# A change to a kernel

A Trainium2 kernel in raw Bass for eight cores. Each change is traced through the code before it is run; then its result is given, and at the end why.

## The inputs

From the reference program:

~~~python
D_MODEL = 1024
BATCH = 16
SEQ = 2048
DEPTH = 2
N_EVEN = (DEPTH + 1) // 2
N_ODD = DEPTH // 2
D_FF = 2816
RMS_EPS = 1e-6
LN_EPS = 1e-5
MIX_WIDTH = D_MODEL
CONV_CH = MIX_WIDTH // 2
CONV_TAPS = 31
SSM_WIDTH = MIX_WIDTH - CONV_CH
SSM_GROUP = 16
SSM_GROUPS = SSM_WIDTH // SSM_GROUP
SSM_STATE = 64
DT_MIN = 1e-3
DT_MAX = 1e-1
IN_WIDTH = 2 * CONV_CH + SSM_WIDTH
N_HEADS = 8
HEAD_DIM = D_MODEL // N_HEADS
MOBA_BLOCK = 256
MOBA_TOPK = 3
Q_CHUNK = 8
kernel_name = "hybrid_conv_s5_moba_macaron"
def setup_inputs(seed: int = 0) -> dict:
    key = jax.random.key(seed)
    ks = jax.random.split(key, 26)
    f32 = jnp.float32
    def nrm(k, shape, scale):
        return jax.random.normal(k, shape, f32) * scale
    x = nrm(ks[0], (BATCH, SEQ, D_MODEL), 1.0)
    ffn_norm = 1.0 + nrm(ks[1], (DEPTH, 2, D_MODEL), 0.02)
    ffn_w1 = nrm(ks[2], (DEPTH, 2, D_MODEL, D_FF), D_MODEL ** -0.5)
    ffn_w3 = nrm(ks[3], (DEPTH, 2, D_MODEL, D_FF), D_MODEL ** -0.5)
    ffn_w2 = nrm(ks[4], (DEPTH, 2, D_FF, D_MODEL), D_FF ** -0.5)
    mix_norm = 1.0 + nrm(ks[5], (DEPTH, D_MODEL), 0.02)
    ab_w_in = nrm(ks[6], (N_EVEN, D_MODEL, IN_WIDTH), D_MODEL ** -0.5)
    conv_w = nrm(ks[7], (N_EVEN, CONV_TAPS, CONV_CH), CONV_TAPS ** -0.5)
    conv_b = nrm(ks[8], (N_EVEN, CONV_CH), 0.02)
    conv_ln_g = 1.0 + nrm(ks[9], (N_EVEN, CONV_CH), 0.02)
    conv_ln_b = nrm(ks[10], (N_EVEN, CONV_CH), 0.02)
    n_idx = jnp.arange(SSM_STATE, dtype=f32)
    ssm_a_re = -0.5 + nrm(ks[11], (N_EVEN, SSM_GROUPS, SSM_STATE), 0.01)
    ssm_a_im = math.pi * n_idx + nrm(ks[12], (N_EVEN, SSM_GROUPS, SSM_STATE), 0.01)
    ssm_b_re = nrm(ks[13], (N_EVEN, SSM_GROUPS, SSM_STATE, SSM_GROUP), (2 * SSM_GROUP) ** -0.5)
    ssm_b_im = nrm(ks[14], (N_EVEN, SSM_GROUPS, SSM_STATE, SSM_GROUP), (2 * SSM_GROUP) ** -0.5)
    ssm_c_re = nrm(ks[15], (N_EVEN, SSM_GROUPS, SSM_GROUP, SSM_STATE), (2 * SSM_STATE) ** -0.5)
    ssm_c_im = nrm(ks[16], (N_EVEN, SSM_GROUPS, SSM_GROUP, SSM_STATE), (2 * SSM_STATE) ** -0.5)
    ssm_d = nrm(ks[17], (N_EVEN, SSM_WIDTH), 1.0)
    ssm_log_dt = jax.random.uniform(ks[18], (N_EVEN, SSM_GROUPS), f32,
                                    minval=math.log(DT_MIN), maxval=math.log(DT_MAX))
    ssm_glu_w = nrm(ks[19], (N_EVEN, SSM_WIDTH, SSM_WIDTH), SSM_WIDTH ** -0.5)
    ssm_glu_b = nrm(ks[20], (N_EVEN, SSM_WIDTH), 0.02)
    ab_w_out = nrm(ks[21], (N_EVEN, MIX_WIDTH, D_MODEL), MIX_WIDTH ** -0.5)
    attn_w_qkv = nrm(ks[22], (N_ODD, D_MODEL, 3 * N_HEADS * HEAD_DIM), D_MODEL ** -0.5)
    attn_w_o = nrm(ks[23], (N_ODD, N_HEADS * HEAD_DIM, D_MODEL), (N_HEADS * HEAD_DIM) ** -0.5)
    final_norm = 1.0 + nrm(ks[24], (D_MODEL,), 0.02)
    return {"x": x, "ffn_norm": ffn_norm, "ffn_w1": ffn_w1, "ffn_w3": ffn_w3, "ffn_w2": ffn_w2,
            "mix_norm": mix_norm, "ab_w_in": ab_w_in, "conv_w": conv_w, "conv_b": conv_b,
            "conv_ln_g": conv_ln_g, "conv_ln_b": conv_ln_b, "ssm_a_re": ssm_a_re,
            "ssm_a_im": ssm_a_im, "ssm_b_re": ssm_b_re, "ssm_b_im": ssm_b_im,
            "ssm_c_re": ssm_c_re, "ssm_c_im": ssm_c_im, "ssm_d": ssm_d,
            "ssm_log_dt": ssm_log_dt, "ssm_glu_w": ssm_glu_w, "ssm_glu_b": ssm_glu_b,
            "ab_w_out": ab_w_out, "attn_w_qkv": attn_w_qkv, "attn_w_o": attn_w_o,
            "final_norm": final_norm}
~~~

## The kernel

This version passes the check below. Parts that the changes do not touch are left out, as marked.

~~~python
import numpy as np
import concourse.bass as bass
import concourse.mybir as mybir
from concourse.bass_utils import run_bass_kernel_spmd
F32 = mybir.dt.float32
BF16 = mybir.dt.bfloat16
AF = mybir.ActivationFunctionType
ALU = mybir.AluOpType
AX = mybir.AxisListType
D = 1024
KC = 8
FF = 2816
# ... lines 13 to 15 left out
TT = 512
# ... lines 17 to 19 left out
class Buf:
    __slots__ = ("name", "w", "r", "dsem", "dcnt", "lo", "hi", "ov")
    placed = []
    def __init__(self, name, lo=None, nbytes=0):
        self.name = name
        self.w = None
        self.r = {}
        self.dsem = {}
        self.dcnt = {}
        self.ov = [self]
        self.lo, self.hi = lo, None
        if lo is not None:
            self.hi = lo + nbytes
            for o in Buf.placed:
                if o.lo < self.hi and self.lo < o.hi:
                    self.ov.append(o)
                    o.ov.append(self)
            Buf.placed.append(self)
# ... lines 38 to 46 left out
    def activation(self, func=None, **kw):
        self.func = func
class Sched:
# ... lines 50 to 55 left out
        self.pr = {k: [] for k in self.eng}
        self.pw = {k: [] for k in self.eng}
# ... lines 58 to 69 left out
        for b0 in writes:
# ... lines 71 to 86 left out
    def op(self, eng, fn, reads=(), writes=(), signal=True):
        if eng == "act":
            self.table(fn)
        self._wait(eng, self._deps(reads, writes))
        ins = fn(self.eng[eng])
        self.ninst += 1
        self.pr[eng].extend(reads)
        self.pw[eng].extend(writes)
        if signal:
            own = self.sem[eng]
            self.cnt[eng] += 1
            ins.then_inc(own, 1)
            v = self.cnt[eng]
            for b in self.pr[eng]:
                b.r[own] = v
            for b in self.pw[eng]:
                b.w = (own, v)
                b.r = {}
            self.pr[eng] = []
            self.pw[eng] = []
        return ins
    def dma(self, q, out, in_, reads=(), writes=()):
        self._wait(q, self._deps(reads, writes))
        owner = writes[0] if writes else reads[0]
        kind = "sw" if q == "pool" else "hw"
        if kind not in owner.dsem:
            owner.dsem[kind] = self.nc.alloc_semaphore("d%d" % self.nds)
            owner.dcnt[kind] = 0
            self.nds += 1
            self.dbufs.append((owner, kind))
        owner.dcnt[kind] += 1
        sem = owner.dsem[kind]
        self.eng[q].dma_start(out=out, in_=in_).then_inc(sem, 16)
        self.ninst += 1
        tag = (sem, 16 * owner.dcnt[kind])
        for b in reads:
            b.r[tag[0]] = tag[1]
        for b in writes:
            b.w = tag
            b.r = {}
# ... lines 127 to 133 left out
    def barrier(self):
        for k in self.eng:
            assert not self.pr[k] and not self.pw[k], "unsignalled ops pending on " + k
        for k in self.eng:
            deps = {self.sem[o]: self.cnt[o] for o in self.eng if o != k and self.cnt[o] > 0}
            for b, kind in self.dbufs:
                deps[b.dsem[kind]] = 16 * b.dcnt[kind]
# ... lines 141 to 149 left out
class Arena:
# ... lines 151 to 155 left out
    def alloc(self, shape, dtype, at=None):
        esz = 2 if dtype == BF16 else 4
        n = int(np.prod(shape[1:]))
        nb = n * esz
        off = self.off if at is None else at
        off = (off + 31) // 32 * 32
        assert off + nb <= self.nbytes, ("arena overflow", off, nb, self.nbytes)
        if at is None:
            self.off = off + nb
        ap = self.t[0:shape[0], off // 2:(off + nb) // 2]
        if dtype != BF16:
            ap = ap.bitcast(dtype)
        if len(shape) == 3:
            ap = ap.rearrange("p (a b) -> p a b", a=shape[1])
        elif len(shape) == 4:
            ap = ap.rearrange("p (a b c) -> p a b c", a=shape[1], b=shape[2])
        elif len(shape) == 5:
            ap = ap.rearrange("p (a b c d) -> p a b c d", a=shape[1], b=shape[2], c=shape[3])
        return ap
def build_program(stages=("ffn00", "mix0", "ffn01", "ffn10", "mix1", "ffn11", "final"), nseq=NSEQ, debug=False):
    nc = bass.Bass("TRN2", target_bir_lowering=False)
    Buf.placed = []
    S = Sched(nc)
# ... lines 179 to 186 left out
    def din(name, shape, dt=F32):
        return nc.dram_tensor(name, list(shape), dt, kind="ExternalInput").ap()
    xT_d = din("xT", [NSEQ, D, L])
    gains_d = din("gains", [128, 7 * KC])
    w1_d = din("w1", [4, D, FF])
    w3_d = din("w3", [4, D, FF])
    w2_d = din("w2", [4, FF, D])
    outT_d = nc.dram_tensor("outT", [NSEQ, D, L], F32, kind="ExternalOutput").ap()
    A = Arena(nc, 207 * 1024)
    xT = A.alloc([128, KC, L], F32)
    gains = A.alloc([128, 7, KC], F32)
    ones_bf = A.alloc([128, 128], BF16)
    epsc = A.alloc([128, 1], F32)
# ... lines 200 to 206 stand in the diff
    rstd = A.alloc([128, TT], F32)
    A.off = (A.off + 31) // 32 * 32
    O_SIL = A.off
    sil = [A.alloc([128, TT], BF16) for _ in range(2)]
    A.off = (A.off + 31) // 32 * 32
    base_off = A.off
    hT = A.alloc([128, KC, 1024], BF16)
    G = A.alloc([128, FC, 1024], BF16)
    NS13 = 3
# ... lines 216 to 218 left out
    PSALL = nc.alloc_psum_tensor("ps", [128, 8 * TT], F32)
    PS = [PSALL[:, i * TT:(i + 1) * TT] for i in range(8)]
    PSB = [Buf("ps%d" % i) for i in range(8)]
    XB = [[Buf("x%d_%d" % (k, b)) for b in range(L // TT)] for k in range(KC)]
    O_H, O_G, O_W13, O_W2 = base_off, base_off + 16 * 1024, base_off + 60 * 1024, base_off + 84 * 1024
    HB = [[Buf("h%d_%d" % (k, t), O_H + 2048 * k + 1024 * t, 1024) for t in range(2)] for k in range(KC)]
# ... lines 225 to 244 left out
    def load_w2(fi, j):
        src = w2_d[fi].rearrange("(fc p) d -> p fc d", p=128)
        S.dma("pool", w2s[:, 2 * j:2 * j + 2], src[:, 2 * j:2 * j + 2], writes=[W2B[j]])
    def rmsnorm_tile(gidx, t0, ntt, dstT, dstB, inplace=False):
        for tt in range(ntt):
            blk = (t0 + tt * TT) // TT
            ps = PS[6]
# ... lines 252 to 275 left out
    def ffn_tile(fi, gidx, t0, do_pre=True, hook=None):
# ... lines 277 to 282 left out
        for fg in range(FC // 2):
            slot, sb = slots.pop(fg)
            for fh in range(2):
                fc = fg * 2 + fh
                for tt in range(2):
                    pa = (pcount % 2) * 2
# ... lines 289 to 295 left out
                    sl = sil[pcount % 2]
# ... lines 297 to 306 left out
        for dc in range(KC):
# ... lines 308 to 322 left out
    def ffn_chain(jobs, last_hook=None, pre=True):
# ... lines 324 to 330 left out
    RB = base_off
    KB = 1024
    def R(off_kb, shape, dt):
        return A.alloc(shape, dt, at=RB + int(off_kb * KB))
    I32 = mybir.dt.int32
    win_d = din("w_in", [D, 1536])
    wout_d = din("w_out", [D, D])
    gluw_d = din("glu_w", [512, 512])
    chk_d = din("chk", [128, 4 * 32])
    glub_d = din("glub", [128, 4])
    sp1_d = din("sp1", [128, 3 * 16])
    sp2_d = din("sp2", [128, 4 * 256])
    cws_d = din("cws", [128, 32 * 40])
    ident_d = din("ident", [128, 128])
    bmask_d = din("bmask", [128, 128])
    delta_d = din("delta", [128, 16])
    blk_d = din("blk", [128, 128])
    scr_t = nc.dram_tensor("scr_t", [128, 32 * 640], BF16, kind="Internal").ap()
    scr_wb = nc.dram_tensor("scr_wb", [128, 4 * 32 * 64], BF16, kind="Internal").ap()
# ... lines 350 to 356 stand in the diff
    S.dma("sp", chk.rearrange("p a b -> p (a b)"), chk_d, writes=[M0CB])
# ... lines 358 to 364 stand in the diff
        size = int(np.prod(shape[1:])) * (2 if dt == BF16 else 4)
        assert size % nb == 0 and lo % 32 == 0
        return ap, [Buf("%s%d" % (name, i), lo + i * (size // nb), size // nb) for i in range(nb)]
    class Arr:
        def __init__(self, ap, b):
            self.ap, self.b = ap, b
        def __getitem__(self, k):
            return Arr(self.ap[k], self.b)
        def v(self, f):
            return Arr(f(self.ap), self.b)
    def ssm_prep(spaces):
        free = [list(x) for x in spaces]
        def T(shape, dt=F32):
            n = -(-int(np.prod(shape[1:])) * (4 if dt != BF16 else 2) // 32) * 32
            for sp_ in free:
                if sp_[1] >= n:
                    lo = sp_[0]
                    sp_[0] += n
                    sp_[1] -= n
                    return Arr(A.alloc(shape, dt, at=lo), Buf("prep", lo, n))
            raise AssertionError("no room in prep for %d" % n)
        jobs = []
        def op(eng, f, reads, write):
            jobs.append(lambda: S.op(eng, f, reads=[r.b for r in reads], writes=[write.b]))
        def tt(o, a, b, alu, eng="dve"):
            op(eng, lambda e: e.tensor_tensor(out=o.ap, in0=a.ap, in1=b.ap, op=alu), [a, b], o)
        def ts(o, a, s1, s2, op0, op1=None):
            if op1 is None:
                op("dve", lambda e: e.tensor_scalar(out=o.ap, in0=a.ap, scalar1=s1, scalar2=None, op0=op0), [a], o)
            else:
                op("dve", lambda e: e.tensor_scalar(out=o.ap, in0=a.ap, scalar1=s1, scalar2=s2, op0=op0, op1=op1), [a], o)
        def act(o, a, func, scale=1.0):
            op("act", lambda e: e.activation(out=o.ap, in_=a.ap, func=func, scale=scale), [a], o)
        def cp(o, a, eng="dve"):
            op(eng, lambda e: e.tensor_copy(out=o.ap, in_=a.ap), [a], o)
        def load(q, o, src):
            jobs.append(lambda: S.dma(q, o.ap, src, writes=[o.b]))
        MUL, ADD, SUB = ALU.mult, ALU.add, ALU.subtract
# ... lines 403 to 416 left out
        sh = [128, 16]
        dt_, mag, ang, t1, t2, cosv, sinv = [T(sh) for _ in range(7)]
# ... lines 419 to 434 left out
        pr, pi_ = T([128, 17, 16]), T([128, 17, 16])
# ... lines 436 to 440 left out
        for n in (1, 2, 4, 8):
            br = pr[:, n].v(lambda a: a.unsqueeze(1).to_broadcast([128, n, 16]))
            bi = pi_[:, n].v(lambda a: a.unsqueeze(1).to_broadcast([128, n, 16]))
            u1, u2 = s1[:, 0:n], s2[:, 0:n]
            lo, hi = slice(1, n + 1), slice(n + 1, 2 * n + 1)
# ... lines 446 to 451 left out
        ir, ii = T([128, 8, 16]), T([128, 8, 16])
        tt(s1, pr[:, 1:9], pr[:, 1:9], MUL)
        tt(s2, pi_[:, 1:9], pi_[:, 1:9], MUL)
        tt(s1, s1, s2, ADD)
        op("dve", lambda e: e.reciprocal(out=s2.ap, in_=s1.ap), [s1], s2)
        tt(ir, pr[:, 1:9], s2, MUL)
        tt(ii, pi_[:, 1:9], s2, MUL)
        ts(ii, ii, -1.0, None, MUL)
        rr, ri = T([128, 16, 16]), T([128, 16, 16])
# ... lines 461 to 471 stand in the diff
        tt(den, den, t1, ADD)
        op("dve", lambda e: e.reciprocal(out=t2.ap, in_=den.ap), [den], t2)
        ts(nr, pr[:, 1], -1.0, None, ADD)
        tt(t1, nr, are, MUL)
        tt(den, pi_[:, 1], aim, MUL)
        tt(t1, t1, den, ADD)
        tt(qre, t1, t2, MUL)
        tt(t1, pi_[:, 1], are, MUL)
        tt(den, nr, aim, MUL)
# ... lines 481 to 490 left out
        tt(Bim, w1_, w2_, ADD)
        big1, big2 = T([128, 4, 16, 16]), T([128, 4, 16, 16])
        Cr, Ci = T([128, 4, 16, 16]), T([128, 4, 16, 16])
        Br, Bi = T([128, 4, 16, 16]), T([128, 4, 16, 16])
        Mr, Mi = T([128, 4, 8, 16]), T([128, 4, 8, 16])
        Cb = T([128, 4, 4, 128], BF16).v(lambda a: a.rearrange("p (o q) g m -> p o q g m", o=2))
        Bb = T([128, 2, 4, 256], BF16)
        wbo = T([128, 2, 2, 8, 64], BF16).v(lambda a: a.rearrange("p q o (a g) n -> p q o a g n", a=2))
        tpo = T([128, 2, 8, 128], BF16).v(lambda a: a.rearrange("p m (a g) n -> p m a g n", a=2))
# ... lines 500 to 505 stand in the diff
            def bp(x):
                return x.v(lambda a: a.rearrange("p k g -> p g k").unsqueeze(3).to_broadcast([128, 4, n, 16]))
            b1, b2 = big1[:, :, 0:n], big2[:, :, 0:n]
            tt(b1, bx(xr), bp(pr_), MUL)
            tt(b2, bx(xi), bp(pi2), MUL)
            tt(o_r, b1, b2, SUB)
            tt(b1, bx(xr), bp(pi2), MUL)
            tt(b2, bx(xi), bp(pr_), MUL)
            if neg:
                op("dve", lambda e: e.scalar_tensor_tensor(out=o_i.ap, in0=b1.ap, scalar=-1.0, in1=b2.ap, op0=MUL, op1=SUB), [b1, b2], o_i)
            else:
                tt(o_i, b1, b2, ADD)
        for g4 in range(4):
            gs = slice(g4 * 4, g4 * 4 + 4)
            cmul(Cr, Ci, cre[:, gs], cim[:, gs], pr[:, 1:17, gs], pi_[:, 1:17, gs], 16, True)
            cmul(Br, Bi, Bre[:, gs], Bim[:, gs], rr[:, :, gs], ri[:, :, gs], 16, False)
            cmul(Mr, Mi, Bre[:, gs], Bim[:, gs], ir[:, :, gs], ii[:, :, gs], 8, False)
            for o, src in ((0, Cr), (1, Ci)):
# ... lines 524 to 530 stand in the diff
                    for gl in range(4):
                        S.op("pe", lambda e, gh=gh, gl=gl, ps=ps: e.matmul(
                            ps[:, gl * 64:(gl + 1) * 64], Bb.ap[64 * gh:64 * gh + 64, o, gl, 128 * q:128 * q + 128],
                            identS.ap[64 * gh:64 * gh + 64, 64 * gh:64 * gh + 64], start=True, stop=True),
                            reads=[Bb.b, identS.b], writes=[psb], signal=(gl == 3))
                    S.op("dve", lambda e, gh=gh, ps=ps: e.tensor_copy(out=wbo.ap[:, q, o, gh], in_=ps[:, 0:256].rearrange("p (b c) -> p b c", b=4)),
                         reads=[psb], writes=[wbo.b])
            for o in range(2):
# ... lines 539 to 541 left out
            def toep(m, gh, g4=g4):
                ps = PS[7]
# ... lines 544 to 550 left out
                dst = tpo.ap[:, m, gh]
# ... lines 552 to 567 left out
            for gg in range(8):
                o_ = tco[gg % 2]
                tt(o_.v(lambda a: a.rearrange("p (k h) -> p k h", h=16)), cwt[:, gg].v(lambda a: a.unsqueeze(2).to_broadcast([128, 40, 16])),
                   deltaS.v(lambda a: a.unsqueeze(1).to_broadcast([128, 40, 16])), MUL, "pool")
                jobs.append(lambda o_=o_, g=g4 * 8 + gg, ct=g4: S.dma("sp", scr_t3[:, g, :], o_.ap, reads=[o_.b], writes=[STB[ct]]))
        return jobs
    win, WINB = place("win", 60, [128, 3, KC, 512], BF16, 3)
    h2b, _hb = place("h2b", 16, [128, KC, 1024], BF16, 16)
# ... lines 576 to 599 stand in the diff
    var, VARB = place("var", (O_RSTD - RB) / 1024.0 + 1, [128, 256], F32, 1)
    def m0_head():
        rmsnorm_tile(4, 0, 2, hT, HB)
        src = win_d.rearrange("(kc p) f -> p kc f", p=128)
        for i, c in enumerate((2, 0, 1)):
            S.dma("pool", win[:, i], src[:, :, c * 512:(c + 1) * 512], writes=[WINB[i]])
    def norm_parts(gidx, blk, dstT, dstB, tt_):
        sl = slice(blk * TT, (blk + 1) * TT)
# ... lines 608 to 623 left out
    def mixer0(s):
        S.dma("sp", wbS.rearrange("p f q o a g n -> p (f q o a g n)"), scr_wb, reads=[SWB], writes=WBB)
        def load_t(ct):
            S.dma("sp", Tt[ct][0].rearrange("p g m n -> p (g m n)"), scr_t[:, 5120 * ct:5120 * (ct + 1)], reads=[STB[ct]], writes=Tt[ct][1])
        load_t(0)
        pcu = [0]
        def proj(pi, wi, ct, tb):
            src, sb = (hT, HB) if tb < 2 else (h2b, H2B)
# ... lines 632 to 643 left out
        def c_in(k, ct, dst, b):
            S.dma("sp", dst[:, ct * 8:ct * 8 + 8].rearrange("p g c -> p (g c)"), scr_x[k][ct].rearrange("i (h g) c -> (i h) (g c)", g=8),
                  reads=[SXB[k][ct]], writes=b[ct * 8:ct * 8 + 8])
        def c_out(k, ct, src, b):
            S.dma("sp", scr_x[k][ct].rearrange("j (h g) c -> (j h) (g c)", g=8), src[:, ct * 8:ct * 8 + 8].rearrange("p g c -> p (g c)"),
                  reads=b[ct * 8:ct * 8 + 8], writes=[SXB[k][ct]])
        def t_in(k, ct, dst, b):
            S.dma("sp", dst[:, ct], scr_x[k][ct].rearrange("j p c -> p j c"), reads=[SXB[k][ct]], writes=[b[ct]])
        pca = [0]
        def ag_unit(ct, tb):
            pa = (pca[0] % 2) * 2
            pca[0] += 1
# ... lines 656 to 702 stand in the diff
        p2[0]()
        for ct in range(4):
            u_unit(ct, 0)
        p2[1]()
        p2[2]()
        p3[0]()
        for ct in range(4):
            u_unit(ct, 1)
        p3[1]()
# ... lines 712 to 756 stand in the diff
            for gg in range(2):
                g = g2 * 2 + gg
                for m in range(5):
                    S.op("pe", lambda e, gg=gg, g=g, m=m: e.matmul(PS[pi][:, gg * 256 + m:(gg + 1) * 256], Ts[:, g % 8, m, :], Vt[:, g, 0:256 - m],
                                                                   start=(m == 0 and gg == 0), stop=(m == 4 and gg == 1)),
                         reads=TB + [VTB[g]], writes=[PSB[pi]], signal=(m == 4 and gg == 1))
            j = g2 % 2
# ... lines 764 to 770 stand in the diff
            yv = yf[:, 2 * g2:2 * g2 + 2].rearrange("p g c -> p (g c)")
            S.op("pool", lambda e: e.tensor_tensor(out=ysq[:, j], in0=yv, in1=yv, op=ALU.mult), reads=[YFB[2 * g2], YFB[2 * g2 + 1]], writes=[YSB[j]])
        def stat(g2):
            j = g2 % 2
            for gg in range(2):
                S.op("pe", lambda e, gg=gg: e.matmul(PS[2][:, 0:256], blkS, ybf[:, j, gg * 256:(gg + 1) * 256], start=(g2 == 0 and gg == 0), stop=(g2 == 15 and gg == 1)),
                     reads=[YBB[j], M0CB], writes=[PSB[2]], signal=(gg == 1))
# ... lines 778 to 841 stand in the diff
                     reads=wB + srcB, writes=[PSB[pi]], signal=(mc == 3))
            xs = xT[:, dc, tb * TT:(tb + 1) * TT].rearrange("p (c j) -> p c j", j=8)
            S.op("dve", lambda e: e.tensor_tensor(out=xs, in0=PS[pi][:].rearrange("p (j c) -> p c j", j=8), in1=xs, op=ALU.add),
                 reads=[PSB[pi], XB[dc][tb]], writes=[XB[dc][tb]])
# ... lines 846 to 870 stand in the diff
    wqkv_d = din("w_qkv", [D, 3 * D])
    wo_d = din("w_o", [D, D])
    tri_d = din("tri", [128, 128])
    negm_d = din("negm", [128, 128])
    ah1, _ab = place("ah1", 16, [128, KC, 1024], BF16, 16)
    AH1B = [[_ab[2 * k + t] for t in range(2)] for k in range(KC)]
    oTa, OTAB = place("oTa", 32, [128, 6, L], BF16, 48)
    oTb, OTBB = place("oTb", 16, [128, 2, L], BF16, 16)
# ... lines 879 to 922 left out
    def qkv_jobs(g):
        slot = g % 2
        jobs = []
        def qk_job(w, dst, dstB, hl, tb):
            src, sb = hsrc(0, tb)
            c0 = (tb % 2) * TT
            pi = [None]
            def half(a):
                def run():
                    if a == 0:
                        pi[0] = next_p()
                    ps = PS[pi[0]]
# ... lines 935 to 943 left out
        def v_job(kt):
            tb = kt // 4
            src, sb = hsrc(0, tb)
# ... lines 947 to 973 left out
        for tb in range(4):
# ... lines 975 to 980 left out
        if g == 0:
            jobs = flat(k_[0:4]) + flat(q_[0:4]) + flat(v_[0:8]) + flat(k_[4:8]) + [km_job(0), km_job(1)] + flat(q_[4:8]) + flat(v_[8:16])
        else:
            jobs = flat(k_) + [km_job(0), km_job(1)] + flat(q_) + flat(v_)
        return [one_job] + jobs + [gate_job]
    def mask_job(slot, idx, hl):
        sl = slice(idx * 16 + hl * 8, idx * 16 + hl * 8 + 8)
# ... lines 988 to 990 left out
    def attention(fill_of):
# ... lines 992 to 1034 left out
        def emit_PV(i):
            g, qb, hl, n, first, last = items[i]
# ... lines 1037 to 1051 left out
            for m, (a, k2) in enumerate(mms):
                kt = 2 * n + k2
                if gated:
                    st = m == 0 or mms[m - 1][0] != a
                    sp = m == len(mms) - 1 or mms[m + 1][0] != a
                else:
                    st = first and m == 0
                    sp = last and m == len(mms) - 1
# ... lines 1060 to 1072 left out
            if last:
                src, sbuf = (acc[:, j], ACCB[j]) if gated else (o3, PSB[ob])
# ... lines 1075 to 1101 left out
    def wo_job(part, dc, tb):
        wsl, wb_ = (woA, WOAB) if part == 0 else (woB, WOBB)
        def run():
            pi = next_p()
            sl = slice(tb * TT, (tb + 1) * TT)
# ... lines 1107 to 1113 left out
    def mixer1(s):
# ... lines 1115 to 1120 left out
        def fill_of(g):
# ... lines 1122 to 1125 left out
            wo_src = wo_d.rearrange("(kc p) f -> p kc f", p=128)
# ... lines 1127 to 1130 left out
        for tb in range(4):
# ... lines 1132 to 1179 left out
    S.wait_all("sp", [b for row in XB for b in row])
# ... lines 1181 to 1183 left out
def _prep_inputs(inputs):
# ... lines 1185 to 1205 left out
    chk = [np.asarray(inputs[k], f)[0].reshape(32, 16).T for k in ("conv_b", "conv_ln_g", "conv_ln_b", "ssm_d")]
    chk = np.broadcast_to(np.stack(chk, axis=1)[None], (8, 16, 4, 32))
# ... lines 1208 to 1253 left out
~~~

## The check

Each version is built for the chip and then run in the instruction-level simulator with its race detector on. The run must end, and the outputs must be finite and agree with the reference within bounds. A version can fail by a data race, a semaphore race, a deadlock, NaN or inf, wrong values, a read of memory that it has not written, or a refusal by the build. The simulator fills memory that was never written with NaN and refuses most reads of bytes that still belong to an earlier tile. The race detector takes semaphore waits and drains, with what follows from them, as order. Queue order serves between TensorE's matmuls and transposes, except in the row-tile case below; on another engine it does not order a compute instruction's write after an earlier compute instruction's read, whatever the distance. It also counts as data races, when nothing orders them, two engines on one PSUM bank and 32-partition quadrant, reads included; two matmuls from different row tiles of one tiling mode into one bank and quadrant; and two Pool instructions in which different Q7 cores both read or both write the same 16 partitions, the cores being counted from each operand's start partition. A wait on an engine's compute instruction covers its earlier compute instructions. Most reads of SBUF or PSUM bytes last written under another tensor's name are refused, padding included.

## Change 1, to the kernel above

~~~diff
--- before.py
+++ after.py
@@ -200,7 +200,7 @@
     chk = A.alloc([128, 4, 32], F32)
     glub = A.alloc([128, 4], F32)
     blkS = A.alloc([128, 128], BF16)
-    atS = A.alloc([128, 2, 2, 16], F32)
+    r16 = A.alloc([128, 16], F32)
     lnepsc = A.alloc([128, 1], F32)
     A.off = (A.off + 31) // 32 * 32
     O_RSTD = A.off
@@ -350,7 +350,9 @@
     scr_toep = nc.dram_tensor("scr_toep", [128, 2 * 32 * 128], BF16, kind="Internal").ap()
     scr_cm = nc.dram_tensor("scr_cm", [128, 4 * 16 * 128], BF16, kind="Internal").ap()
     scr_x = [[nc.dram_tensor("scr_x%d_%d" % (k, c), [8, 128, 256], BF16, kind="Internal").ap() for c in range(4)] for k in range(4)]
+    scr_e = nc.dram_tensor("scr_e", [128, 4 * 1024], F32, kind="Internal").ap()
     STB = [Buf("scr_t%d" % i) for i in range(4)]
+    SEB = Buf("scr_e")
     SWB, STO, SCM = Buf("scr_wb"), Buf("scr_toep"), Buf("scr_cm")
     SXB = [[Buf("scr_x%d_%d" % (k, c)) for c in range(4)] for k in range(4)]
     M0CB = Buf("m0const")
@@ -358,7 +360,7 @@
     S.dma("sp", glub, glub_d, writes=[M0CB])
     S.dma("pool", blkS, blk_d, writes=[M0CB])
     S.op("dve", lambda e: e.memset(lnepsc, LN_EPS), writes=[M0CB])
-    ATB = Buf("atS")
+    R16B = Buf("r16")
     def place(name, off_kb, shape, dt, nb=1):
         lo = RB + int(off_kb * KB)
         ap = A.alloc(shape, dt, at=lo)
@@ -461,11 +463,20 @@
         for i in range(16):
             cp(rr[:, i], pr[:, 15 - i], "pool")
             cp(ri[:, i], pi_[:, 15 - i], "pool")
-        at4 = Arr(atS, ATB)
-        cp(at4[:, 0, 0], pr[:, 16])
-        cp(at4[:, 1, 1], pr[:, 16])
-        cp(at4[:, 1, 0], pi_[:, 16])
-        ts(at4[:, 0, 1], pi_[:, 16], -1.0, None, MUL)
+        rv = Arr(r16, R16B)
+        m2 = T(sh)
+        tt(m2, mag, mag, MUL)
+        tt(t1, m2, m2, MUL)
+        tt(t2, t1, t1, MUL)
+        tt(rv, t2, t2, MUL)
+        wr, wi = T([128, 11, 16]), T([128, 11, 16])
+        cp(wr[:, 0], cosv)
+        cp(wi[:, 0], sinv)
+        for k in range(10):
+            tt(t1, wr[:, k], wr[:, k], MUL)
+            tt(t2, wi[:, k], wi[:, k], MUL)
+            tt(wr[:, k + 1], t1, t2, SUB)
+            op("dve", lambda e, k=k: e.scalar_tensor_tensor(out=wi.ap[:, k + 1], in0=wr.ap[:, k], scalar=2.0, in1=wi.ap[:, k], op0=MUL, op1=MUL), [wr, wi], wi)
         den, nr, qre, qim = [T(sh) for _ in range(4)]
         tt(den, are, are, MUL)
         tt(t1, aim, aim, MUL)
@@ -500,6 +511,25 @@
         cwt = T([128, 8, 40])
         tco = [T([128, 640], BF16) for _ in range(2)]
         scr_t3 = scr_t.rearrange("p (g m) -> p g m", g=32)
+        ev = T([128, 2, 4, 128])
+        def phases(g4):
+            gs = slice(g4 * 4, g4 * 4 + 4)
+            e1 = big1.v(lambda a: a.rearrange("p a b c -> p (a b c)")[:, 0:256].rearrange("p (a b) -> p a b", a=4))
+            e2 = big2.v(lambda a: a.rearrange("p a b c -> p (a b c)")[:, 0:256].rearrange("p (a b) -> p a b", a=4))
+            jobs.append(lambda: S.op("dve", lambda e: e.memset(ev.ap[:, 0, :, 0:1], 1.0), writes=[ev.b]))
+            jobs.append(lambda: S.op("dve", lambda e: e.memset(ev.ap[:, 1, :, 0:1], 0.0), writes=[ev.b]))
+            for k in range(7):
+                n = 1 << k
+                wb = [x[:, 4 + k, gs].v(lambda a: a.unsqueeze(2).to_broadcast([128, 4, n])) for x in (wr, wi)]
+                f1, f2 = e1[:, :, 0:n], e2[:, :, 0:n]
+                lo, hi = slice(0, n), slice(n, 2 * n)
+                tt(f1, ev[:, 0, :, lo], wb[0], MUL)
+                tt(f2, ev[:, 1, :, lo], wb[1], MUL)
+                tt(ev[:, 0, :, hi], f1, f2, SUB)
+                tt(f1, ev[:, 0, :, lo], wb[1], MUL)
+                tt(f2, ev[:, 1, :, lo], wb[0], MUL)
+                tt(ev[:, 1, :, hi], f1, f2, ADD)
+            jobs.append(lambda: S.dma("sp", scr_e[:, g4 * 1024:(g4 + 1) * 1024], ev.ap.rearrange("p o g s -> p (o g s)"), reads=[ev.b], writes=[SEB]))
         def cmul(o_r, o_i, xr, xi, pr_, pi2, n, neg):
             def bx(x):
                 return x.v(lambda a: a.unsqueeze(2).to_broadcast([128, 4, n, 16]))
@@ -524,7 +554,12 @@
                 for q in range(2):
                     act(Cb[:, o, q], src[:, :, 8 * q:8 * q + 8].v(lambda a: a.rearrange("p g j h -> p g (j h)")), AF.Copy)
                 act(Bb[:, o], (Br, Bi)[o].v(lambda a: a.rearrange("p g k h -> p g (k h)")), AF.Copy)
-            jobs.append(lambda g4=g4: S.dma("sp", scr_cm[:, g4 * 2048:(g4 + 1) * 2048], Cb.ap.rearrange("p o q g m -> p (o q g m)"), reads=[Cb.b], writes=[SCM]))
+            for o in range(2):
+                for gh in range(2):
+                    jobs.append(lambda g4=g4, o=o, gh=gh: S.dma(
+                        "sp", scr_cm[64 * o:64 * o + 64, (gh * 4 + g4) * 1024:(gh * 4 + g4 + 1) * 1024],
+                        Cb.ap[64 * gh:64 * gh + 64, o].rearrange("p q g m -> p (q g m)"), reads=[Cb.b], writes=[SCM]))
+            phases(g4)
             def trans(o, q):
                 for gh in range(2):
                     ps, psb = PS[6 + gh], PSB[6 + gh]
@@ -576,24 +611,25 @@
     H2B = [[_hb[2 * k + t] for t in range(2)] for k in range(KC)]
     uT, UB = place("uT", 32, [128, 4, 8, 256], BF16, 4)
     vT, VB = place("vT", 84, [128, 4, 8, 256], BF16, 4)
-    y1, Y1B = place("y1", 116, [128, 4, 8, 256], BF16, 4)
+    y1, Y1B = place("y1", 84, [128, 4, 8, 256], BF16, 4)
+    mcA, MCAB = place("mcA", 100, [128, 4, 8, 256], BF16, 4)
     Ut, UTB = place("Ut", 100, [128, 32, 256], BF16, 32)
     Vt, VTB = place("Vt", 116, [128, 32, 256], BF16, 32)
     wbS, WBB = place("wbS", 116, [128, 8192], BF16, 1)
     wbS = wbS.rearrange("p (f q o a g n) -> p f q o a g n", f=4, q=2, o=2, a=2, g=4)
-    Xbf, XBFB = place("Xbf", 60, [128, 2, 16, 128], BF16, 1)
-    Xh, XHB = place("Xh", 58, [128, 16, 2, 16], F32, 16)
-    ring, RGB = place("ring", 132, [128, 8, 2, 48], F32, 8)
-    ring = ring.rearrange("p s o (k g) -> p s o k g", k=3)
+    Xbf, XBFB = place("Xbf", 60, [128, 32, 128], BF16, 1)
+    Ev, EVB = place("Ev", 32, [128, 4, 2, 512], F32, 4)
+    rt = [place("rt0", 132, [128, 512], F32), place("rt1", 134, [128, 512], F32), place("rt2", 58, [128, 512], F32),
+          place("rt3", (O_RSTD - RB) / 1024.0, [128, 512], F32)]
     Tt = [place("Tt%d" % i, o_, [128, 8, 5, 128], BF16, 1) for i, o_ in enumerate((48, 32, 72, 48))]
     yf, YFB = place("yf", 0, [128, 32, 256], F32, 32)
-    toepS, TOEPB = place("toepS", 32, [128, 8192], BF16, 1)
+    toepS, TOEPB = place("toepS", 0, [128, 8192], BF16, 1)
     toepS = toepS.rearrange("p (f m a g n) -> p f m a g n", f=4, m=2, a=2, g=4)
-    cmS, CMB = place("cmS", 68, [128, 8192], BF16, 1)
-    cmS = cmS.rearrange("p (f o q g n) -> p f o q g n", f=4, o=2, q=2, g=4)
+    cmS, CMB = place("cmS", 16, [128, 8192], BF16, 1)
+    cmS = cmS.rearrange("p (a f q g n) -> p a f q g n", a=2, f=4, q=2, g=4)
     gluwS, GLWB = place("gluw", 132, [128, 4, 512], BF16, 1)
-    woA0, WOA0B = place("woA0", 100, [128, 4, D], BF16, 1)
-    woB0, WOB0B = place("woB0", 48, [128, 4, D], BF16, 1)
+    woA0, WOA0B = place("woA0", 48, [128, 4, D], BF16, 1)
+    woB0, WOB0B = place("woB0", 32, [128, 4, D], BF16, 1)
     ybf, YBB = place("ybf", (O_SIL - RB) / 1024.0, [128, 2, 512], BF16, 2)
     ysq, YSB = place("ysq", 82, [128, 2, 512], BF16, 2)
     mean, MEANB = place("mean", (O_RSTD - RB) / 1024.0, [128, 256], F32, 1)
@@ -656,47 +692,57 @@
             sg, sgb = sil[pca[0] % 2], SILB[pca[0] % 2]
             proj(pa, 1, ct, tb)
             proj(pa + 1, 2, ct, tb)
-            S.op("act", lambda e: e.activation(out=sg, in_=PS[pa + 1][:], func=AF.Sigmoid), reads=[PSB[pa + 1]], writes=[sgb])
-            S.op("dve", lambda e: e.tensor_tensor(out=vT[:, ct, :, tb * 64:(tb + 1) * 64].rearrange("p i c -> p c i"), in0=sg.rearrange("p (c i) -> p c i", i=8),
-                                                  in1=PS[pa][:].rearrange("p (c i) -> p c i", i=8), op=ALU.mult),
+            S.op("act", lambda e: e.activation(out=sg.rearrange("p (i c) -> p i c", i=8), in_=PS[pa + 1][:].rearrange("p (c i) -> p i c", i=8), func=AF.Sigmoid), reads=[PSB[pa + 1]], writes=[sgb])
+            S.op("dve", lambda e: e.tensor_tensor(out=vT[:, ct, :, tb * 64:(tb + 1) * 64], in0=sg.rearrange("p (i c) -> p i c", i=8),
+                                                  in1=PS[pa][:].rearrange("p (c i) -> p i c", i=8), op=ALU.mult),
                  reads=[sgb, PSB[pa]], writes=[VB[ct]])
-        def wb_unit(half, ct):
-            gh = ct // 2
+        def wb_unit(k):
             for o in range(2):
-                bk = 4 + 2 * o + ct % 2
-                for g8 in range(8):
-                    g = ct * 8 + g8
-                    gl = g % 16
-                    for q in range(2):
-                        S.op("pe", lambda e, o=o, bk=bk, g8=g8, g=g, gl=gl, q=q: e.matmul(
-                            PS[bk][64 * gh:64 * gh + 64, g8 * 64:(g8 + 1) * 64], wbS[:, gl // 4, q, o, gh, gl % 4, :],
-                            Ut[:, g, half * 128:half * 128 + 128].rearrange("p (s q) -> p q s", q=2)[:, q], start=(q == 0), stop=(q == 1)),
-                            reads=WBB + [UTB[g]], writes=[PSB[bk]], signal=(g8 == 7 and q == 1))
-            if ct == 3:
-                scan_lim[0] = 16 * (half + 1)
-        pv = PSALL[:, 2048:4096].rearrange("p (o g s) -> p s o g", o=2, g=16)
-        scan_t, scan_b, scan_lim = [0], [0], [0]
-        def scan(n):
-            while n > 0 and scan_t[0] < 128:
-                t = scan_t[0]
-                while scan_b[0] < min(scan_lim[0], t // 4 + 2):
-                    b = scan_b[0]
-                    s0, r0 = b % 16 * 4, b % 2 * 4
-                    S.op("act", lambda e: e.activation(out=ring[:, r0:r0 + 4, :, 2, :], in_=pv[:, s0:s0 + 4], func=AF.Copy),
-                         reads=PSB[4:8], writes=RGB[r0:r0 + 4])
-                    scan_b[0] += 1
-                assert t // 4 < scan_b[0]
-                rg = ring[:, t % 8]
-                prev = Xh[:, (t - 1) % 16]
-                S.op("dve", lambda e: e.tensor_tensor(out=rg[:, :, 0:2, :], in0=prev.unsqueeze(1).to_broadcast([128, 2, 2, 16]), in1=atS, op=ALU.mult),
-                     reads=[XHB[(t - 1) % 16], ATB], writes=[RGB[t % 8]])
-                S.op("dve", lambda e: e.tensor_reduce(out=Xh[:, t % 16], in_=rg.rearrange("p o k g -> p o g k"), axis=AX.X, op=ALU.add),
-                     reads=[RGB[t % 8]], writes=[XHB[t % 16]])
-                if t % 8 == 7:
-                    h8 = t % 16 - 7
-                    S.op("act", lambda e: e.activation(out=Xbf[:, :, :, t - 7:t + 1], in_=Xh[:, h8:h8 + 8].rearrange("p s o g -> p o g s"), func=AF.Copy),
-                         reads=XHB[h8:h8 + 8], writes=XBFB)
-                scan_t[0] += 1
+                bk = 4 + 2 * (k % 2) + o
+                for gh in range(2):
+                    for j in range(4):
+                        g = gh * 16 + k * 4 + j
+                        for q in range(2):
+                            S.op("pe", lambda e, o=o, bk=bk, gh=gh, j=j, g=g, q=q: e.matmul(
+                                PS[bk][64 * gh:64 * gh + 64, j * 128:(j + 1) * 128], wbS[:, k, q, o, gh, j, :],
+                                Ut[:, g, :].rearrange("p (s q) -> p q s", q=2)[:, q], start=(q == 0), stop=(q == 1)),
+                                reads=WBB + [UTB[g]], writes=[PSB[bk]], signal=(gh == 1 and j == 3 and q == 1))
+        rot = []
+        def rot_jobs(k):
+            b0 = 4 + 2 * (k % 2)
+            er, ei, eb = Ev[:, k, 0], Ev[:, k, 1], EVB[k]
+            t = [x[0] for x in rt]
+            tb_ = [x[1][0] for x in rt]
+            def tt(o, a, b, alu):
+                rot.append(lambda: S.op("dve", lambda e: e.tensor_tensor(out=o[0], in0=a[0], in1=b[0], op=alu), reads=[a[1], b[1]], writes=[o[1]]))
+            T_ = [(t[i], tb_[i]) for i in range(4)]
+            br, bi = (PS[b0][:], PSB[b0]), (PS[b0 + 1][:], PSB[b0 + 1])
+            er, ei = (er, eb), (ei, eb)
+            MUL, ADD, SUB = ALU.mult, ALU.add, ALU.subtract
+            tt(T_[0], br, er, MUL)
+            tt(T_[1], bi, ei, MUL)
+            tt(T_[0], T_[0], T_[1], ADD)
+            tt(T_[1], bi, er, MUL)
+            tt(T_[2], br, ei, MUL)
+            tt(T_[1], T_[1], T_[2], SUB)
+            for src, dst in ((0, 2), (1, 3)):
+                for j in range(4):
+                    sl = slice(j * 128, (j + 1) * 128)
+                    rot.append(lambda src=src, dst=dst, sl=sl, gl=4 * k + j: S.op("dve", lambda e: e.tensor_tensor_scan(
+                        out=t[dst][:, sl], data0=r16[:, gl:gl + 1].to_broadcast([128, 128]), data1=t[src][:, sl], initial=0.0, op0=MUL, op1=ADD),
+                        reads=[R16B, tb_[src]], writes=[tb_[dst]]))
+            for o, (ea, eb2, alu) in enumerate(((er, ei, SUB), (ei, er, ADD))):
+                tt(T_[0], T_[2], ea, MUL)
+                tt(T_[1], T_[3], eb2, MUL)
+                for gh in range(2):
+                    g0 = gh * 16 + k * 4
+                    ps = slice(64 * gh, 64 * gh + 64)
+                    rot.append(lambda o=o, g0=g0, ps=ps, alu=alu: S.op("dve", lambda e: e.tensor_tensor(
+                        out=Xbf[64 * o:64 * o + 64, g0:g0 + 4, :].rearrange("p g s -> p (g s)"), in0=t[0][ps], in1=t[1][ps], op=alu),
+                        reads=[tb_[0], tb_[1]], writes=XBFB))
+        def rotate(n):
+            while rot and n > 0:
+                rot.pop(0)()
                 n -= 1
         p2 = norm_parts(4, 2, h2b, H2B, 0)
         p3 = norm_parts(4, 3, h2b, H2B, 1)
@@ -712,45 +758,72 @@
         p3[2]()
         ag_unit(0, 0)
         ag_unit(0, 1)
-        S.op("dve", lambda e: e.memset(Xh[:, 15], 0.0), writes=[XHB[15]])
-        for ct in range(4):
+        prev = None
+        for ct in (0, 2, 1, 3):
             u_unit(ct, 2)
             u_unit(ct, 3)
             t_out(0, ct, uT, UB)
-            if ct > 0:
-                c_in(0, ct - 1, Ut, UTB)
+            if prev is not None:
+                c_in(0, prev, Ut, UTB)
+            prev = ct
         c_in(0, 3, Ut, UTB)
+        for k in range(4):
+            S.dma("sp", Ev[:, k].rearrange("p o x -> p (o x)"), scr_e[:, k * 1024:(k + 1) * 1024], reads=[SEB], writes=[EVB[k]])
+            rot_jobs(k)
         ag_unit(0, 2)
         ag_unit(0, 3)
         t_out(1, 0, vT, VB)
-        load_t(1)
-        wb_unit(0, 0)
         ag_unit(1, 0)
-        wb_unit(0, 1)
-        ag_unit(1, 1)
-        wb_unit(0, 2)
-        wb_unit(0, 3)
-        for tb in range(2, 4):
+        wb_unit(0)
+        wb_unit(1)
+        for tb in range(1, 4):
             ag_unit(1, tb)
-            scan(8)
+            rotate(6)
         t_out(1, 1, vT, VB)
+        wb_unit(2)
         for tb in range(4):
             ag_unit(2, tb)
-            scan(8)
+            rotate(6)
+            if tb == 2:
+                wb_unit(3)
+                for ct in range(2):
+                    c_in(1, ct, Vt, VTB)
         t_out(1, 2, vT, VB)
-        for tb in range(2):
+        for tb in range(4):
             ag_unit(3, tb)
-            scan(8)
-        for ct in range(4):
-            wb_unit(1, ct)
-        for ct in range(3):
-            c_in(1, ct, Vt, VTB)
-        for tb in range(2, 4):
-            ag_unit(3, tb)
-            scan(6)
+            rotate(7)
         t_out(1, 3, vT, VB)
+        c_in(1, 2, Vt, VTB)
+        S.dma("sp", toepS.rearrange("p f m a g n -> p (f m a g n)"), scr_toep, reads=[STO], writes=TOEPB)
+        S.dma("sp", cmS.rearrange("p a f q g n -> p (a f q g n)"), scr_cm, reads=[SCM], writes=CMB)
+        c_in(1, 3, Vt, VTB)
         load_t(2)
-        c_in(1, 3, Vt, VTB)
+        load_t(1)
+        rotate(1000)
+        S.dma("pool", gluwS, gluw_d.rearrange("(kc p) f -> p kc f", p=128), writes=GLWB)
+        for g2 in range(16):
+            pi = 4 + g2 % 4
+            for gg in range(2):
+                g = g2 * 2 + gg
+                gh, gl = g // 16, g % 16
+                po = PS[pi][:, gg * 256:(gg + 1) * 256].rearrange("p (s q) -> p q s", q=2)
+                uv = Ut[:, g].rearrange("p (s q) -> p q s", q=2)
+                S.op("pe", lambda e, gg=gg, g=g, gh=gh, gl=gl: e.matmul(PS[pi][:, gg * 256:(gg + 1) * 256], toepS[:, gl // 4, 0, gh, gl % 4, :], Ut[:, g, :], start=(gg == 0), stop=False),
+                     reads=TOEPB + [UTB[g]], writes=[PSB[pi]], signal=False)
+                S.op("pe", lambda e, gh=gh, gl=gl, po=po, uv=uv: e.matmul(po[:, 1], toepS[:, gl // 4, 1, gh, gl % 4, :], uv[:, 0], start=False, stop=False),
+                     reads=TOEPB + [UTB[g]], writes=[PSB[pi]], signal=False)
+                for q in range(2):
+                    last = gg == 1 and q == 1
+                    S.op("pe", lambda e, q=q, g=g, gh=gh, gl=gl, po=po, last=last: e.matmul(po[:, q, 1:128], cmS[:, gh, gl // 4, q, gl % 4, :], Xbf[:, g, 0:127],
+                                                                                          start=False, stop=last),
+                         reads=CMB + XBFB, writes=[PSB[pi]], signal=last)
+            S.op("act", lambda e: e.activation(out=Ut[:, g2 * 2:g2 * 2 + 2, :].rearrange("p g c -> p (g c)"), in_=PS[pi][:], func=AF.Gelu_apprx_tanh),
+                 reads=[PSB[pi]], writes=[UTB[g2 * 2], UTB[g2 * 2 + 1]])
+            if g2 % 4 == 3:
+                c_out(3, g2 // 4, Ut, UTB)
+                if g2 > 3:
+                    t_in(3, g2 // 4 - 1, y1, Y1B)
+        t_in(3, 3, y1, Y1B)
         def conv(g2):
             Ts, TB = Tt[g2 // 4]
             pi = g2 % 2
@@ -764,7 +837,7 @@
             for gg in range(2):
                 g = g2 * 2 + gg
                 pc = PS[pi][:, gg * 256:(gg + 1) * 256]
-                S.op("act", lambda e, g=g, pc=pc: e.activation(out=yf[:, g], in_=pc, func=AF.Identity, bias=chk[:, 0, g:g + 1]),
+                S.op("dve", lambda e, g=g, pc=pc: e.tensor_scalar(out=yf[:, g], in0=pc, scalar1=chk[:, 0, g:g + 1], scalar2=None, op0=ALU.add),
                      reads=[PSB[pi], M0CB], writes=[YFB[g]])
                 S.op("act", lambda e, gg=gg, g=g, pc=pc: e.activation(out=ybf[:, j, gg * 256:(gg + 1) * 256], in_=pc, func=AF.Identity, bias=chk[:, 0, g:g + 1]),
                      reads=[PSB[pi], M0CB], writes=[YBB[j]])
@@ -778,64 +851,28 @@
             for gg in range(2):
                 S.op("pe", lambda e, gg=gg: e.matmul(PS[3][:, 0:256], blkS, ysq[:, j, gg * 256:(gg + 1) * 256], start=(g2 == 0 and gg == 0), stop=(g2 == 15 and gg == 1)),
                      reads=[YSB[j], M0CB], writes=[PSB[3]], signal=(gg == 1))
+        wo_src = wout_d.rearrange("(kc p) f -> p kc f", p=128)
         conv(0)
         for g2 in range(16):
             if g2 + 1 < 16:
                 conv(g2 + 1)
             if g2 == 3:
                 load_t(3)
-            if g2 == 7:
-                S.dma("sp", toepS.rearrange("p f m a g n -> p (f m a g n)"), scr_toep, reads=[STO], writes=TOEPB)
+            if g2 == 8:
+                S.dma("pool", woB0, wo_src[:, 4:8, :], writes=WOB0B)
             stat(g2)
-            scan(4)
-        scan(128)
-        S.dma("sp", cmS.rearrange("p f o q g n -> p (f o q g n)"), scr_cm, reads=[SCM], writes=CMB)
-        wo_src = wout_d.rearrange("(kc p) f -> p kc f", p=128)
-        S.dma("pool", gluwS, gluw_d.rearrange("(kc p) f -> p kc f", p=128), writes=GLWB)
-        S.dma("pool", woB0, wo_src[:, 4:8, :], writes=WOB0B)
+        S.dma("pool", woA0, wo_src[:, 0:4, :], writes=WOA0B)
         S.op("act", lambda e: e.activation(out=mean, in_=PS[2][:, 0:256], func=AF.Copy, scale=1.0 / 512), reads=[PSB[2]], writes=MEANB)
         S.op("act", lambda e: e.activation(out=var, in_=PS[2][:, 0:256], func=AF.Square, scale=1.0 / 512), reads=[PSB[2]], writes=VARB)
         S.op("dve", lambda e: e.scalar_tensor_tensor(out=var, in0=PS[3][:, 0:256], scalar=1.0 / 512, in1=var, op0=ALU.mult, op1=ALU.subtract),
              reads=[PSB[3]] + VARB, writes=VARB)
         S.op("act", lambda e: e.activation(out=var, in_=var, func=AF.Ln, bias=lnepsc), reads=VARB + [M0CB], writes=VARB)
         S.op("act", lambda e: e.activation(out=var, in_=var, func=AF.Exp, scale=-0.5), reads=VARB, writes=VARB)
-        for g2 in range(16):
-            pi = (0, 1, 3, 4)[g2 % 4]
-            for gg in range(2):
-                g = g2 * 2 + gg
-                gh, gl = g // 16, g % 16
-                hs = slice(64 * gh, 64 * gh + 64)
-                po = PS[pi][:, gg * 256:(gg + 1) * 256].rearrange("p (s q) -> p q s", q=2)
-                uv = Ut[:, g].rearrange("p (s q) -> p q s", q=2)
-                S.op("pe", lambda e, gg=gg, g=g, gh=gh, gl=gl: e.matmul(PS[pi][:, gg * 256:(gg + 1) * 256], toepS[:, gl // 4, 0, gh, gl % 4, :], Ut[:, g, :], start=(gg == 0), stop=False),
-                     reads=TOEPB + [UTB[g]], writes=[PSB[pi]], signal=False)
-                S.op("pe", lambda e, gh=gh, gl=gl, po=po, uv=uv: e.matmul(po[:, 1], toepS[:, gl // 4, 1, gh, gl % 4, :], uv[:, 0], start=False, stop=False),
-                     reads=TOEPB + [UTB[g]], writes=[PSB[pi]], signal=False)
-                for q in range(2):
-                    for o in range(2):
-                        last = gg == 1 and q == 1 and o == 1
-                        S.op("pe", lambda e, q=q, o=o, hs=hs, gl=gl, po=po, last=last: e.matmul(po[:, q, 1:128], cmS[hs, gl // 4, o, q, gl % 4, :], Xbf[hs, o, gl, 0:127],
-                                                                                              start=False, stop=last),
-                             reads=CMB + XBFB, writes=[PSB[pi]], signal=last)
-            S.op("act", lambda e: e.activation(out=Ut[:, g2 * 2:g2 * 2 + 2, :].rearrange("p g c -> p (g c)"), in_=PS[pi][:], func=AF.Gelu_apprx_tanh),
-                 reads=[PSB[pi]], writes=[UTB[g2 * 2], UTB[g2 * 2 + 1]])
-            if g2 % 4 == 3:
-                ct = g2 // 4
-                c_out(3, ct, Ut, UTB)
-                yv = yf[:, ct * 8:ct * 8 + 8]
-                yb = YFB[ct * 8:ct * 8 + 8]
-                S.op("dve", lambda e: e.tensor_tensor(out=yv, in0=yv, in1=mean.unsqueeze(1).to_broadcast([128, 8, 256]), op=ALU.subtract), reads=yb + MEANB, writes=yb)
-                S.op("dve", lambda e: e.tensor_tensor(out=yv, in0=yv, in1=var.unsqueeze(1).to_broadcast([128, 8, 256]), op=ALU.mult), reads=yb + VARB, writes=yb)
-        for ct in range(4):
-            for g in range(ct * 8, ct * 8 + 8):
-                S.op("act", lambda e, g=g: e.activation(out=Vt[:, g], in_=yf[:, g], func=AF.Silu, scale=chk[:, 1, g:g + 1], bias=chk[:, 2, g:g + 1]),
-                     reads=[YFB[g], M0CB], writes=[VTB[g]])
-            c_out(2, ct, Vt, VTB)
-        for ct in range(4):
-            t_in(3, ct, y1, Y1B)
-        S.dma("pool", woA0, wo_src[:, 0:4, :], writes=WOA0B)
-        for ct in range(4):
-            t_in(2, ct, vT, VB)
+        def ln(ct):
+            yv = yf[:, ct * 8:ct * 8 + 8]
+            yb = YFB[ct * 8:ct * 8 + 8]
+            S.op("dve", lambda e: e.tensor_tensor(out=yv, in0=yv, in1=mean.unsqueeze(1).to_broadcast([128, 8, 256]), op=ALU.subtract), reads=yb + MEANB, writes=yb)
+            S.op("dve", lambda e: e.tensor_tensor(out=yv, in0=yv, in1=var.unsqueeze(1).to_broadcast([128, 8, 256]), op=ALU.mult), reads=yb + VARB, writes=yb)
         def wo_unit(pi, w, wB, src, srcB, dc, tb):
             for mc in range(4):
                 S.op("pe", lambda e, mc=mc: e.matmul(PS[pi][:], w[:, mc, dc * 128:(dc + 1) * 128], src[:, mc, :, tb * 64:(tb + 1) * 64], start=(mc == 0), stop=(mc == 3)),
@@ -846,25 +883,34 @@
         for tb in range(4):
             sl = slice(tb * 64, (tb + 1) * 64)
             for ot in range(4):
-                pi = 4 + ot
+                pi = 4 * (1 - tb % 2) + ot
                 for ct in range(4):
                     S.op("pe", lambda e, pi=pi, ct=ct, ot=ot: e.matmul(PS[pi][:], gluwS[:, ct, ot * 128:(ot + 1) * 128], y1[:, ct, :, sl], start=(ct == 0), stop=(ct == 3)),
                          reads=GLWB + Y1B, writes=[PSB[pi]], signal=(ct == 3))
             for ot in range(4):
                 sg, sgb = sil[ot % 2], SILB[ot % 2]
-                S.op("act", lambda e, ot=ot, sg=sg: e.activation(out=sg, in_=PS[4 + ot][:], func=AF.Sigmoid, bias=glub[:, ot:ot + 1]),
-                     reads=[PSB[4 + ot], M0CB], writes=[sgb])
+                S.op("act", lambda e, ot=ot, sg=sg: e.activation(out=sg, in_=PS[4 * (1 - tb % 2) + ot][:], func=AF.Sigmoid, bias=glub[:, ot:ot + 1]),
+                     reads=[PSB[4 * (1 - tb % 2) + ot], M0CB], writes=[sgb])
                 y_ = y1[:, ot, :, sl]
                 S.op("dve", lambda e, sg=sg, y_=y_: e.tensor_tensor(out=y_, in0=y_, in1=sg.rearrange("p (j c) -> p j c", j=8), op=ALU.mult),
                      reads=[sgb, Y1B[ot]], writes=[Y1B[ot]])
+            ln(tb)
+        for ct in range(4):
+            for g in range(ct * 8, ct * 8 + 8):
+                S.op("act", lambda e, g=g: e.activation(out=Vt[:, g], in_=yf[:, g], func=AF.Silu, scale=chk[:, 1, g:g + 1], bias=chk[:, 2, g:g + 1]),
+                     reads=[YFB[g], M0CB], writes=[VTB[g]])
+            c_out(2, ct, Vt, VTB)
+            if ct > 0:
+                t_in(2, ct - 1, mcA, MCAB)
+        t_in(2, 3, mcA, MCAB)
         pw = 0
         for part in range(2):
             for tb in range(4):
                 for dc in range(KC):
                     if part == 0:
-                        wo_unit(2 + pw % 2, woB0, WOB0B, y1, Y1B, dc, tb)
+                        wo_unit(pw % 4, woB0, WOB0B, y1, Y1B, dc, tb)
                     else:
-                        wo_unit(2 + pw % 2, woA0, WOA0B, vT, VB, dc, tb)
+                        wo_unit(pw % 4, woA0, WOA0B, mcA, MCAB, dc, tb)
                     pw += 1
                 if part == 1 and tb == 1:
                     rmsnorm_tile(1, 0, 2, hT, HB)
~~~

### Trace

1. The hunks, in order.
- `atS` (256 B) becomes `r16` (64 B).
- New DRAM `scr_e`, Buf `SEB`.
- `ATB` becomes `R16B`.
- Prep: `m2`, `rv`, `wr`/`wi` [128,11,16] on DVE; `t1`, `t2` reused.
- Prep: `ev` (4 KiB), `phases` using `big1`/`big2`, DMA into `scr_e`.
- `scr_cm` is written by four DMAs per `g4`; `phases(g4)` is called.
- Placements in KiB: `y1` 84, `mcA` 100, `Xbf` 60, `Ev` 32, `rt` 132/134/58/rstd, `toepS` 0, `cmS` 16, `woA0` 48, `woB0` 32.
- `ag_unit` views change; `wb_unit(k)` uses banks 4–7; `rot_jobs`/`rotate` replace `scan`.
- New mixer order; the Toeplitz/C loop moves before `conv`, on banks 4–7.
- `conv`: the `yf` write moves from ACT to DVE and reads `PS[pi]`, banks 0/1.
- The `wout` loads move; `ln` is added.
- GLU banks alternate 4–7 and 0–3; Silu moves; `wo_unit` uses `pw % 4`.

2. Prep. The powers of `mag` run 2, 4, 8, 16 into `rv`. `wr[k]`/`wi[k]` hold the angle times 2^k, and `phases` reads index 4+k up to 10, inside 11. `ev` column 0 is memset; trips n=1, 8 and 64 fill [1,2), [8,16) and [64,128), so all 128 columns are written before the DMA. `t1` is rewritten by `tt(t1, aim, aim, MUL)` and `t2` by the reciprocal before later use. Prep grows by 4096+2·704+64 = 5568 B. The `spaces` argument is in lines left out, so that total cannot be formed.

3. `scr_cm`. Each source `Cb.ap[64*gh:64*gh+64, o]` has 2·4·128 = 1024 elements. Destinations are rows 64·o and column blocks `gh*4+g4` = 0..7, which tile [128, 8192] once. The view `a f q g n` matches, with `a`=gh and `f`=g4. Rows 64·o+state agree with `Xbf[64*o:64*o+64, ...]`. All four name `writes=[SCM]`, and the load names `reads=[SCM]`.

4. Banks 4–7 against the deferred `rot` list. Each k adds 6+8+2·(2+2) = 22 jobs, 88 in all. The PSUM reads lie within the first six jobs of each k: 0–5, 22–27, 44–49, 66–71.
- `wb_unit(0)` and `wb_unit(1)` precede job 0.
- `wb_unit(2)` rewrites banks 4/5 after 18 jobs, so k=0's reads are recorded in `PSB[4].r` and `PSB[5].r`.
- `wb_unit(3)` rewrites banks 6/7 after 18+18 = 36 jobs, past 27.
- Jobs 44 and 66 come after their producers.
- The Toeplitz loop follows `rotate(1000)`.
Only DVE reads these banks in this phase, and each tensor_tensor has one PSUM input.

5. Accumulation in `wb_unit`. Per (gh, j), q=0 starts and q=1 adds at once. The Trainium skill, PSUM — Partial Sum Buffer, states that a first matmul clears bits and not data over bank × quadrants, so finished groups keep their values. Output columns j·128 reach 512, one bank. All operands span 128 rows, so there is a single row tile. In the Toeplitz loop only `gg == 0` starts, and gg=1's first matmul overwrites the cleared columns 256–511.

6. Does `load_t(1)` destroy `Ev` too early? `Tt[1]` covers 32–42 KiB. `Ev[k]` sits at 32+4k, so k=0, 1 and half of 2 are hit. Jobs issued before it number 18+24+28 = 70, more than 66, so k≤2 is finished. The remaining jobs 70–87 read `Ev[3]` at 44–48, outside `Tt[1]`. The placed Bufs overlap, so the DMA sees those readers.

7. Other overlaps.
- `Ev` over `uT`: loaded after the last `t_out(0, ...)`.
- `Xbf` 60–68 over `win[:,0]`, the u weights: the first write is job 16, after all `u_unit`.
- `Vt` over `wbS`: `c_in(1, ...)` follows `wb_unit(3)`.
- `toepS`/`cmS` over `hT`/`h2b`: loaded after `ag_unit(3,3)`.
- `gluwS` over `rt0`/`rt1`: after `rotate(1000)`.
- `y1` over `vT`: after `t_out(1,3)`.
- `mcA` over `Ut`: after `c_out(3,3)`.
- `woB0` over `Tt[1]`: at g2=8, while `Tt[1]` serves g2 4–7.
- `woA0` over `Tt[3]`: after the loop.
- `rt3` shares the rstd bytes with `mean`/`var`, which are written later.
`Xbf` is fully covered by o, gh and k before `Xbf[:, g, 0:127]` is read.

8. Rotation arithmetic. With z = e^{-iθs}x, the inputs are `br·er + bi·ei` and `bi·er − br·ei`, as coded. The scan is z = r16·z + input from 0. The return is `T2·er − T3·ei` and `T2·ei + T3·er`. Both SBUF inputs of each op start on the same partition, so the different-quadrant hang described in the Trainium skill, VectorE: DVE Perf Modes, does not arise. The final op's output starts at 64·o and its inputs at 64·gh; that rule concerns inputs only. Whether the builder accepts this shift and the broadcast `data0` is not decided by the printed lines.

9. `conv(0)`, pi=0. The last matmul signals and sets `PSB[0].w`. Then for gg=0:
- DVE: `tensor_scalar(out=yf[:, g], in0=pc, ...)`, `reads=[PSB[pi], M0CB], writes=[YFB[g]]`.
- ACT: `activation(out=ybf[...], in_=pc, ...)`, `reads=[PSB[pi], M0CB], writes=[YBB[j]]`.
gg=1 repeats this on columns 256–511 of the same bank, all four quadrants. Before the change both reads were ACT instructions. Now two engines read bank 0.

10. Does any wait order them? `PSB[pi]` is only in `reads` for both. In `op`, a read records `b.r[own] = v` and leaves `b.w` at the PE tag, so the ACT read finds the PE tag as the writer, not the DVE instruction. ACT's write target `YBB[0]` overlaps `sil`, whose DVE readers are the earlier `ag_unit` multiplies; a wait on those does not cover the later `tensor_scalar`. DVE's write target `YFB[0]` overlaps `toepS`, whose readers are PE, and `hT`. The PE matmuls of `conv(0)` precede both reads and carry no order between them. The Pool square reads `YFB` and orders only Pool behind DVE. The body of `_deps` is in lines left out; the printed `Buf` has no field that marks a PSUM bank or makes a read exclusive. On the printed lines both engines are released by the same PE increment. The check counts two engines on one bank and quadrant as a race, reads included. The same pair recurs at g2=1 (bank 1), g2=8 and g2=15.

11. Remaining places. For tb=1 the GLU writes banks 0–3, and its `writes=[PSB[pi]]` meets the recorded readers of `PS[2]` and `PS[3]`. `ln(tb)` for tb 0–3 covers all 32 groups before Silu. `wo_unit` banks 0–3 have DVE as the only reader. In `ag_unit`, ACT reads `PS[pa+1]` and DVE reads `PS[pa]`, which are separate banks. The removed `scan` carried waits only on `RGB`, `XHB`, `ATB`, `XBFB` and banks 4–7, and the surviving ones are covered in steps 4 and 7.

12. Weighing. Placement, bank reuse and arithmetic close. Prep space and builder acceptance of the scan are open on unseen lines and would come first only if they fail. The unordered DVE and ACT reads of `PS[0]` in `conv(0)` hold on every schedule, since no wait links them. The forecast is a data race of the PSUM bank kind, met at the first `conv` call.

Verdict before the run: it fails with a data race (chance of passing: 14 in 100).

### Result

The version failed with a data race.

~~~text
PsumBankConflict: PSUM bank conflict (core 0): Activation READ(ps) and the earlier DVE READ(ps) both use PSUM bank 0, partitions 0-31, and nothing orders them: the earlier instruction is DVE instruction #738 and engine Activation is only synchronized with DVE instructions through #737.
Prior Instruction I-6509 : DVE TensorScalarPtr out=[dt.float32@arena_set+17760:[[52992, 128], [1, 256]]] in=[dt.float32@ps_set:[[4096, 128], [1, 256]], dt.float32@arena_set+16512:[[52992, 128], [1, 1]]] op0=AluOpType.add reverse0=False op1=AluOpType.bypass reverse1=False apply_transpose=False is_tensor_scalar_addr=False is_scalar_tensor_tensor=False is_tensor_tensor_scan=False negate_second_output=False  update:S[s_dve]++1
Current Instruction I-6513 : ACT Activation out=[dt.bfloat16@arena_set+34496:[[105984, 128], [1, 256]]] in=[dt.float32@ps_set:[[4096, 128], [1, 256]], dt.float32@arena_set+16512:[[52992, 128], [1, 1]], 1, 0] func=ActivationFunctionType.Identity  update:S[s_act]++1
~~~

## Trying a fix

Steps 9 and 10 found it: DVE #738 (I-6509) is `conv(0)`'s `yf` read of bank 0, the Activation read I-6513 is the `ybf` one, ordered only through #737. Copying `ybf` from `yf` leaves DVE the sole reader at every `g2`, with `yf` still on DVE.

~~~diff
--- before.py
+++ after.py
@@ -840,6 +840,6 @@
                 S.op("dve", lambda e, g=g, pc=pc: e.tensor_scalar(out=yf[:, g], in0=pc, scalar1=chk[:, 0, g:g + 1], scalar2=None, op0=ALU.add),
                      reads=[PSB[pi], M0CB], writes=[YFB[g]])
-                S.op("act", lambda e, gg=gg, g=g, pc=pc: e.activation(out=ybf[:, j, gg * 256:(gg + 1) * 256], in_=pc, func=AF.Identity, bias=chk[:, 0, g:g + 1]),
-                     reads=[PSB[pi], M0CB], writes=[YBB[j]])
+                S.op("act", lambda e, gg=gg, g=g: e.activation(out=ybf[:, j, gg * 256:(gg + 1) * 256], in_=yf[:, g], func=AF.Copy),
+                     reads=[YFB[g]], writes=[YBB[j]])
             yv = yf[:, 2 * g2:2 * g2 + 2].rearrange("p g c -> p (g c)")
             S.op("pool", lambda e: e.tensor_tensor(out=ysq[:, j], in0=yv, in1=yv, op=ALU.mult), reads=[YFB[2 * g2], YFB[2 * g2 + 1]], writes=[YSB[j]])
~~~

ACT now waits on the DVE write through `YFB[g]` and reads only SBUF, so banks 0 and 1 are shared by PE and DVE alone, and PE's next write waits for DVE. The bias is already in `yf`, so `ybf` keeps its rounded value. No space is added. The later GLU and `wo_unit` banks each have one reader at a time; values of the new rotation and a later hidden fault remain the risk. Chance of passing: 84 in 100.

The patched version passed the check.

The pass confirms that the bank fault of `conv` is gone and that it hid no second one that the check finds; the patched version was not run on a chip. The patch cures the fault: ACT no longer reads `PS[pi]` there, and `yf` stays on DVE as the change wanted. Given up is the freedom of each `ybf` copy to start before DVE has written `yf[:, g]`. The printed lines show no other place to mend.

## Why change 1 failed

The deciding rule is in the Trainium skill, PSUM — Partial Sum Buffer: two engines may not access one bank and quadrant at once, reads included. Before the change both reads stood on ACT, one engine, so they needed no wait between them.

A chip could be harmed too: the same page reports status 1004 and mostly wrong data for overlapping ScalarE and VectorE reads. Both reads are released by one PE increment, so overlap is likely; not run on a chip.

The trace in hindsight. The forecast was right. Steps 9 and 10 decided it, and step 12 placed the race in `conv(0)`. Step 10 rested on the left-out body of `_deps`; the message settles that nothing ordered the two reads. Step 2 left prep space open on the unprinted `spaces`, and step 8 left open the builder's acceptance of the broadcast `data0` and the partition shift. The failing version already built and ran as far as `conv`, which closes both doubts for the build, and the pass of the patched version bears out the values of the rotation within the check's bounds. The trace named no second fault, and the run of the patched version showed none.

To carry over. When one of two reads of a PSUM bank is moved to another engine and both touch the same 32-partition quadrant, check that something orders the two readers. A dependency tracker that lists the bank only under `reads` for both can release them on the same matmul increment.
